# A change to a kernel

A Trainium2 kernel in Tile. Each change is traced through the code before it is run; then its result is given, and at the end why.

## The inputs

From the reference program:

~~~python
D_MODEL = 1024
BATCH = 1
SEQ = 512
DEPTH = 2
BRANCH_W = D_MODEL // 2
N_BRANCHES = 3
POOL_WINDOWS = (2, 4, 8, 16)
POOL_GROUPS = 4
POOL_GROUP_W = BRANCH_W // POOL_GROUPS
RET_HEADS = 4
RET_HEAD_DIM = BRANCH_W // RET_HEADS
RET_CHUNK = 128
ROPE_BASE = 10000.0
RWKV_HEAD_DIM = 64
RWKV_HEADS = BRANCH_W // RWKV_HEAD_DIM
RWKV_W_LORA = 64
RWKV_A_LORA = 64
RWKV_SHIFT_W = 3 * BRANCH_W + RWKV_W_LORA + RWKV_A_LORA
IN_SPLIT_SIZES = (BRANCH_W, BRANCH_W, BRANCH_W, BRANCH_W, BRANCH_W, BRANCH_W,
                  RWKV_SHIFT_W, BRANCH_W, N_BRANCHES * D_MODEL)
D_IN = sum(IN_SPLIT_SIZES)
NORM_EPS = 1e-6
RET_NORM_EPS = 1e-5
RWKV_NORM_EPS = 64e-5
D_MIX = D_MODEL
HEAD_DIM = 64
D_SC = D_MIX // 4
D_ATT = D_MIX // 2
D_CC = D_MIX // 4
N_Q_HEADS = D_ATT // HEAD_DIM
N_KV_HEADS = 2
GQA_GROUP = N_Q_HEADS // N_KV_HEADS
SC_WIDTH = 3
CC_WIDTH = 31
WINDOW = 128
BLOCK = 128
ROPE_THETA = 10000.0
D_FF = 2816
LN_EPS = 1e-5
ALPHA = (2.0 * DEPTH) ** 0.25
def setup_inputs(seed=0):
    out = dict(first_inputs(seed))
    for name, value in second_inputs(seed + 1).items():
        if name != "x":
            out[name + "_2"] = value
    return out
def setup_inputs(seed=0):
    import zlib
    import numpy as np
    out = dict(_drawn_inputs(seed))
    spreads = {}
    factors = {'b_ada': 4.332,
     'pool_scale': 3.501,
     'ret_norm_g': 6.714,
     'rwkv_w2': 7.247,
     'rwkv_a0': 7.234,
     'rwkv_k_k': 4.161,
     'rwkv_k_a': 4.036,
     'rwkv_ln_w': 6.194,
     'rwkv_ln_b': 40.415,
     'attn_sink_2': 8.0,
     'cc_conv_b_2': 8.0,
     'cc_ln_g_2': 8.0,
     'cc_ln_b_2': 8.0}
    for name, (base, spread) in spreads.items():
        noise = np.random.default_rng([zlib.crc32(name.encode()), seed]).standard_normal(out[name].shape)
        drawn = base * np.exp(spread * noise) if base else spread * noise
        out[name] = __import__('jax').numpy.asarray(drawn.astype(out[name].dtype))
    for name, factor in factors.items():
        out[name] = (out[name] * factor).astype(out[name].dtype)
    return out
~~~

## The kernel

This version passes the check below. Parts that the changes do not touch are left out, as marked.

~~~python
import math
from contextlib import ExitStack
import numpy as np
import concourse.bass as bass
import concourse.tile as tile
from concourse import mybir
from concourse._compat import with_exitstack
F32 = mybir.dt.float32
F32R = mybir.dt.float32r
I32 = mybir.dt.int32
AF = mybir.ActivationFunctionType
ALU = mybir.AluOpType
AX = mybir.AxisListType
PSUM = bass.MemoryType.PSUM
DRAM = bass.MemoryType.DRAM
P = 128
T = 512
NT = T // P
D = 1024
KD = D // P
DEPTH = 2
W = 512
DFF = 2816
NFF = DFF // 256
U = 1024
C = 64
NCH = T // C
RET_HEADS = 4
ALPHA = (2.0 * DEPTH) ** 0.25
DECAY_HALF = -0.5 * math.exp(-0.5)
_SIZES1 = dict(pool_u=512, pool_g=512, q=512, k=512, v=512, ret_g=512, rw_r=512, rw_wl=64,
               rw_k=512, rw_v=512, rw_al=64, rw_g=512, gates=3072)
_OFF1 = {}
_o = 0
# ... lines 35 to 44 left out
def _fm_pair(w, col):
    c = w[:, col:col + 256].reshape(2, 4, P, 256).transpose(0, 2, 1, 3)
    return list(c.reshape(2, P, U))
def _tm(w, col, rows):
    wt = w.reshape(-1, P, w.shape[1])
    return [np.concatenate([wt[r][:, col:col + 512] for r in rr], axis=1) for rr in rows]
def _pack_weights(inp):
    units = []
    pairs8 = [(0, 1), (2, 3), (4, 5), (6, 7)]
    for l in range(DEPTH):
        w = inp["w_in"][l]
        for n in ("rw_r", "rw_k", "rw_v"):
            for j in range(2):
                units += _fm_pair(w, _OFF1[n] + 256 * j)
        wa = np.concatenate([w[:, _OFF1["rw_wl"]:][:, :64], w[:, _OFF1["rw_al"]:][:, :64]], axis=1)
        units.append(wa.reshape(8, P, P).transpose(1, 0, 2).reshape(P, U))
        for n in T1_PARTS:
            if n in ("q", "k", "v"):
                units += _tm(w, _OFF1[n], pairs8)
            else:
                for j in range(2):
                    units += _fm_pair(w, _OFF1[n] + 256 * j)
        def gates(n, j):
            return _fm_pair(w, _OFF1["gates"] + n * D + 256 * j)
        def branch(n, j):
            b = inp["w_branch"][l, n][:, 256 * j:256 * (j + 1)]
            return [b.reshape(4, P, 256).transpose(1, 0, 2).reshape(P, U)]
        for n in range(2):
            for j in range(4):
                units += gates(n, j)
        for n in range(2):
            for j in range(4):
                units += branch(n, j)
        for j in range(4):
            units += gates(2, j) + branch(2, j)
        for hf in range(2):
            units += _tm(inp["w_out"][l], 512 * hf, pairs8)
    for l in range(DEPTH):
        for f in (1, 2):
            if f == 2:
                w = inp["w_in_2"][l]
                units += _fm_pair(w, _OFF2["cc_g"]) + _fm_pair(w, _OFF2["cc_a"])
                units += _tm(w, _OFF2["q"], pairs8)
                units += _fm_pair(w, _OFF2["kv"])
                for n in ("sc_c", "sc_h", "sc_b"):
                    units += _fm_pair(w, _OFF2[n])
                for hf in range(2):
                    units += _tm(inp["w_out_2"][l], 512 * hf, [(0, 1), (6, 7), (2, 3), (4, 5)])
            gu = inp[f"ffn{f}_w_gu_2"][l]
            for j in range(NFF):
                units += _fm_pair(gu, 256 * j) + _fm_pair(gu, DFF + 256 * j)
            dn = inp[f"ffn{f}_w_down_2"][l]
            for hf in range(2):
                units += _tm(dn, 512 * hf, [(2 * i, 2 * i + 1) for i in range(DFF // 256)])
    return np.stack(units)
def _cols(v):
    return np.ascontiguousarray(np.asarray(v).reshape(-1, P).T)
V1 = {}
V2 = {}
def _pack_vectors(inp):
    out1, out2 = [], []
    for l in range(DEPTH):
        mu = inp["rwkv_shift_mu"][l]
        r, wl, k, v, al = np.split(mu, (512, 576, 1088, 1600))
        parts = [("mu", np.concatenate([r, k, v, wl, al])), ("w0", inp["rwkv_w0"][l]), ("a0", inp["rwkv_a0"][l]),
                 ("k_k", inp["rwkv_k_k"][l]), ("k_a", inp["rwkv_k_a"][l]), ("r_k", inp["rwkv_r_k"][l].reshape(-1)),
                 ("ln_w", inp["rwkv_ln_w"][l]), ("ln_b", inp["rwkv_ln_b"][l]),
                 ("ret_g", inp["ret_norm_g"][l]), ("pool_s", inp["pool_scale"][l])]
        cols, o = [], 0
        for n, a in parts:
            c = _cols(a)
            V1[n] = (o, c.shape[1])
# ... lines 117 to 120 left out
        sw = inp["sc_conv_w_2"][l]
        parts = [("ccw", cw.reshape(31, 2, P).transpose(2, 1, 0).reshape(P, 62)),
                 ("scw", sw.reshape(3, 2, P).transpose(2, 1, 0).reshape(P, 6)),
                 ("ccb", _cols(inp["cc_conv_b_2"][l])), ("ccg", _cols(inp["cc_ln_g_2"][l])),
                 ("ccn", _cols(inp["cc_ln_b_2"][l]))]
        cols, o = [], 0
        for n, c in parts:
            V2[n] = (o, c.shape[1])
            o += c.shape[1]
# ... lines 130 to 134 left out
C2 = {}
def _build(parts, where):
    cols, o = [], 0
    for n, a in parts:
        a = np.asarray(a, np.float32).reshape(P, -1)
        where[n] = (o, a.shape[1])
        o += a.shape[1]
        cols.append(a)
    return np.ascontiguousarray(np.concatenate(cols, axis=1))
def _constants():
# ... lines 145 to 149 left out
    def upper(s):
        return ((r // (2 * s)) == (c // (2 * s))) & ((r // s) % 2 == 0) & ((c // s) % 2 == 1)
# ... lines 152 to 156 left out
    def bd(m):
        return np.concatenate([m & (r // 64 == 0), m & (r // 64 == 1)], axis=1)
# ... lines 159 to 164 left out
    fix = np.ones((P, 4, 16), f)
    for g, w in enumerate((2, 4, 8, 16)):
        fix[:, g, :] = w / np.minimum(np.arange(16) + 1, w)
    c1 = _build([
# ... lines 169 to 200 left out
class Model:
    def __init__(self, ctx, tc, I, out):
        self.tc, self.nc, self.I, self.out = tc, tc.nc, I, out
        self.unit = 0
        self.serial = 0
        self.g = ctx.enter_context(tc.tile_pool(name="g", bufs=1))
        self.ps = ctx.enter_context(tc.tile_pool(name="ps", bufs=1, space=PSUM))
        self.dr = ctx.enter_context(tc.tile_pool(name="dr", bufs=1, space=DRAM))
        nc = self.nc
        c0 = self.g.tile([P, I["c0"].shape[1]], F32, tag="c0", name="c0")
        nc.sync.dma_start(out=c0, in_=I["c0"])
        self.ident = c0[:, 0:P]
        self.cm = self.g.tile([P, 8], F32, tag="cm", name="cm")
# ... lines 214 to 217 left out
    def nm(self, s):
        self.serial += 1
        return f"{s}_{self.serial}"
    def s8(self, name, dt=F32, shape=None):
        return self.pool.tile(shape or [P, 4, 512], dt, tag="s8", name=self.nm(name), bufs=self.nslots)
    def s8x(self, name, dt=F32, shape=None):
        return self.g.tile(shape or [P, 4, 512], dt, tag="x", name=self.nm(name), bufs=2)
    def sm(self, name, shape, tag, bufs=2, dt=F32, pool=None):
        return (pool or self.pool).tile(shape, dt, tag=tag, name=self.nm(name), bufs=bufs)
    def t2k(self, name, shape=None):
        return self.g.tile(shape or [P, 512], F32, tag="t2k", name=self.nm(name), bufs=3)
    def acc(self):
        return self.ps.tile([P, 512], F32, tag="acc", name=self.nm("acc"), bufs=4)
    def ms(self, shape=None):
        return self.ps.tile(shape or [P, 512], F32, tag="ms", name=self.nm("ms"), bufs=4)
    def raw(self, src):
        t = self.g.tile([P, U], F32, tag="raw", name=self.nm("raw"), bufs=3)
        self.nc.sync.dma_start(out=t, in_=src)
        return t
    def wunit(self):
        nc = self.nc
        raw = self.raw(self.I["wp"][self.unit])
        self.unit += 1
        hi = self.g.tile([P, U], F32R, tag="whi", name=self.nm("whi"), bufs=4)
        lo = self.g.tile([P, U], F32R, tag="wlo", name=self.nm("wlo"), bufs=4)
        nc.scalar.activation(out=hi, in_=raw, func=AF.Copy)
        nc.vector.tensor_tensor(out=lo, in0=raw, in1=hi.bitcast(F32), op=ALU.subtract)
        return hi, lo
    def mm(self, out, lhsT, rhs, start=True, stop=True):
        self.nc.tensor.matmul(out, lhsT=lhsT, rhs=rhs, start=start, stop=stop)
    def mm3(self, out, a, b, start, stop):
        self.mm(out, a[0], b[0], start, False)
        self.mm(out, a[0], b[1], False, False)
        self.mm(out, a[1], b[0], False, stop)
    def fm(self, units, m, xT, width=256, ktiles=8):
        ps = self.acc()
        per = U // width
        for k in range(ktiles):
            hi, lo = units[k // per]
            c = (k % per) * width + m * P
            self.mm3(ps, (hi[:, c:c + P], lo[:, c:c + P]), (xT[0](k), xT[1](k)), k == 0, k == ktiles - 1)
        return ps
    def fm_pair(self, xT):
        u = [self.wunit() for _ in range(2)]
        for m in range(2):
            yield m, self.fm(u, m, xT)
    def tmg(self, xT, kts):
        accs = [self.acc() for _ in range(NT)]
        n = len(kts)
        for u in range(n // 2):
            hi, lo = self.wunit()
            for t in range(NT):
                for k in range(2):
                    kk = kts[2 * u + k]
                    a = (xT[0](kk)[:, t * P:(t + 1) * P], xT[1](kk)[:, t * P:(t + 1) * P])
                    b = (hi[:, k * 512:(k + 1) * 512], lo[:, k * 512:(k + 1) * 512])
                    self.mm3(accs[t], a, b, u == 0 and k == 0, 2 * u + k == n - 1)
        return accs
    def tt(self, out, a, b, op, eng=None):
        (eng or self.nc.vector).tensor_tensor(out=out, in0=a, in1=b, op=op)
    def stt(self, out, a, s, b, op0, op1):
        self.nc.vector.scalar_tensor_tensor(out=out, in0=a, scalar=s, in1=b, op0=op0, op1=op1)
    def ts(self, out, a, s1, s2, op0, op1=None, eng=None):
        kw = {} if op1 is None else {"op1": op1}
        (eng or self.nc.vector).tensor_scalar(out=out, in0=a, scalar1=s1, scalar2=s2, op0=op0, **kw)
    def act(self, out, a, func=AF.Copy, **kw):
        self.nc.scalar.activation(out=out, in_=a, func=func, **kw)
    def split(self, hi, lo, src):
        self.act(hi, src)
        self.tt(lo, src, hi.bitcast(F32), ALU.subtract)
    def new_T(self):
        return [self.s8("xh", F32R) for _ in range(2)], [self.s8("xl", F32R) for _ in range(2)]
    def transpose_split(self, hl, src, t):
        hi, lo = hl
        sl = slice(t * P, (t + 1) * P)
        for f in range(2):
            ps = self.ms([P, 4, P])
            for k in range(4):
                self.nc.tensor.transpose(ps[:, k, :], src[:, (f * 4 + k) * P:(f * 4 + k + 1) * P], self.ident)
            self.split(hi[f][:, :, sl], lo[f][:, :, sl], ps)
    @staticmethod
    def kget(hl):
        return tuple((lambda k, h=h: h[k // 4][:, k % 4, :]) for h in hl)
    def rsqrt(self, out, var, eps, mul=None):
        nc = self.nc
        n = out.shape[1]
        e = self.cm[:, self.cmi[eps]:self.cmi[eps] + 1]
        h = self.cm[:, 0:1]
        if n > 1:
            e = e.to_broadcast([P, n])
            h = h.to_broadcast([P, n])
        nc.gpsimd.tensor_tensor(out=out, in0=var, in1=e, op=ALU.add)
        nc.gpsimd.tensor_tensor(out=out, in0=out, in1=h, op=ALU.pow)
    def block1(self, x, layers=range(DEPTH)):
        nc, I = self.nc, self.I
        with ExitStack() as st:
            self.pool = st.enter_context(self.tc.tile_pool(name="p1", bufs=1))
            self.nslots = 15
            c1 = self.pool.tile([P, I["c1"].shape[1]], F32, tag="c1", name="c1")
            nc.sync.dma_start(out=c1, in_=I["c1"])
            self.k1 = lambda n: c1[:, C1[n][0]:C1[n][0] + C1[n][1]]
            self.cr = self.pool.tile([P, 352], F32R, tag="cr", name="cr")
# ... lines 320 to 332 left out
            for l in layers:
                more = (lambda: self.ada(l + 1)) if l + 1 in layers else (lambda: None)
                x, mods = self.layer1(x, l, mods, spill, more)
                if l + 1 in layers:
                    spill = self.dr.tile([T, D], F32, tag="xs", name=self.nm("xs"))
# ... lines 338 to 344 left out
    def load_x(self, src):
        x = []
        for a in range(NT // 2):
            X = self.s8x("x", shape=[P, 2, D])
            for b in range(2):
                t = 2 * a + b
                self.nc.sync.dma_start(out=X[:, b, :], in_=src[t * P:(t + 1) * P, :])
                x.append(X[:, b, :])
        return x
    def rms(self, x):
        nc = self.nc
        st = self.sm("st", [P, 2, 6], "st", 4)
        mv = self.sm("mv", [P, 2], "mv", 4)
        rs = self.sm("rs", [P, 1], "rs", 4)
        for hf in range(2):
            nc.vector.bn_stats(out=st[:, hf, :], in_=x[:, hf * 512:(hf + 1) * 512])
        nc.vector.bn_aggr(out=mv, in_=st)
        self.stt(mv[:, 1:2], mv[:, 0:1], mv[:, 0:1], mv[:, 1:2], ALU.mult, ALU.add)
        self.rsqrt(rs, mv[:, 1:2], 1e-6)
        return rs
    def ada(self, l):
        ab = self.s8("ab", shape=[P, 2, D])
        self.modulation(l, ((1, ab[:, 0, :]), (0, ab[:, 1, :])))
        return ab
    def ada_gate(self, l):
        gate = self.sm("gate", [P, D], "gate", 1)
        self.modulation(l, ((2, gate),))
        return gate
    def modulation(self, l, parts):
        nc, I = self.nc, self.I
        for q, dst in parts:
            for k in range(KD):
                r = self.raw(I["w_ada"][l, k * P:(k + 1) * P, q * D:(q + 1) * D])
                if k == 0:
                    self.ts(dst, r, self.csum[:, 0:1], None, ALU.mult)
                else:
                    self.stt(dst, r, self.csum[:, k:k + 1], dst, ALU.mult, ALU.add)
            r = self.g.tile([P, U], F32, tag="raw", name=self.nm("raw"), bufs=3)
            nc.sync.dma_start(out=r[0:1, :], in_=I["b_ada"][l:l + 1, q * D:(q + 1) * D])
            self.tt(dst[0:1, :], dst[0:1, :], r[0:1, :], ALU.add)
            if q == 1:
                r = self.raw(I["norm_g"][l].partition_broadcast(P))
            for hf in range(2):
                s = slice(hf * 512, (hf + 1) * 512)
                ps = self.ms()
                self.mm(ps, self.k1("ones"), dst[:, s])
                if q == 1:
                    self.stt(dst[:, s], ps, 1.0, r[:, s], ALU.add, ALU.mult)
                else:
                    self.act(dst[:, s], ps, AF.Copy, scale=1.0 if q == 0 else 0.5)
    def rotary_tables(self):
        nc = self.nc
# ... lines 397 to 404 left out
        two_pi = 2.0 * math.pi
        parts, rest = [], two_pi
        for bits in (6, 14, 22):
            c = math.floor(rest * 2.0 ** bits) / 2.0 ** bits
            parts.append(c)
            rest -= c
        parts.append(float(np.float32(rest)))
        magic = 1.5 * 2.0 ** 23
        for i, quarter in ((0, 0.25), (1, 0.0)):
            self.ts(n, ang, 1.0 / two_pi, quarter, ALU.mult, ALU.add)
            self.ts(n, n, magic, magic, ALU.add, ALU.subtract)
            src = ang
            for c in parts:
                self.stt(r, n, -c, src, ALU.mult, ALU.add)
                src = r
            if i == 0:
                self.ts(r, r, float(np.float32(math.pi / 2)), None, ALU.add)
# ... lines 422 to 424 left out
    def layer1(self, x, l, mods, spill, more):
        nc, I = self.nc, self.I
        ab = mods
        n1 = I["v1"].shape[2]
        v1 = self.sm("v1", [P, n1], "v1", 1)
        nc.sync.dma_start(out=v1, in_=I["v1"][l])
        vec = lambda n: v1[:, V1[n][0]:V1[n][0] + V1[n][1]]
        d1 = self.sm("d1", [P, 37], "d1", 1)
        der, o = {}, 0
        for n, src, a, b in (("omu", "mu", -1.0, 1.0), ("w0", "w0", 0.5, 0.0), ("a0", "a0", 0.5, 0.0),
                             ("ka", "k_a", 0.5, 0.0), ("ka1", "k_a", -0.5, 1.0), ("ps", "pool_s", 0.5, 0.0),
                             ("rg", "ret_g", 0.5, 0.0)):
            w = V1[src][1]
            der[n] = d1[:, o:o + w]
            self.ts(der[n], vec(src), a, b, ALU.mult, ALU.add)
            o += w
        hl = self.new_T()
        for t in range(NT):
            rs = self.rms(x[t])
            h = self.g.tile([P, U], F32, tag="raw", name=self.nm("h"), bufs=3)
            self.stt(h, x[t], rs, ab[:, 0, :], ALU.mult, ALU.mult)
            self.tt(h, h, ab[:, 1, :], ALU.add)
            self.transpose_split(hl, h, t)
        xT = self.kget(hl)
        rw = self.rwkv_front(l, xT, vec, der)
        self.rwkv_chunks(rw)
        yF = self.rwkv_norm(rw, vec)
        far = {}
        for n in T1_PARTS:
            tm = n in ("q", "k", "v")
            far[n] = self.dr.tile([T, 512] if tm else [P, 4, 512], F32, tag="far_" + n, name=self.nm("far"), bufs=2)
            if tm:
                for t, ps in enumerate(self.tmg(xT, list(range(8)))):
                    s = self.t2k("st")
                    self.act(s, ps)
                    nc.sync.dma_start(out=far[n][t * P:(t + 1) * P, :], in_=s)
            else:
                for j in range(2):
                    for m, ps in self.fm_pair(xT):
                        s = self.t2k("st")
                        if n == "pool_u":
                            self.act(s, ps)
                        else:
                            self.act(s, ps, AF.Tanh, scale=0.5)
                            self.stt(s, s, 1.0, ps, ALU.add, ALU.mult)
                        nc.sync.dma_start(out=far[n][:, 2 * j + m, :], in_=s)
        gate = self.ada_gate(l)
        op = self.pool_mixer(l, far, vec, der)
        orr = self.rwkv_gate(yF, rw, far)
        ort = self.retention(far, der)
        mods = more()
        tg = [[self.s8("mg") for _ in range(2)] for _ in range(2)]
        merged = tg[0]
        for i in range(2):
            for j in range(4):
                for m, ps in self.fm_pair(xT):
                    d = 2 * j + m
                    self.act(tg[i][d // 4][:, d % 4, :], ps, AF.Tanh, scale=0.5)
        for i, o in enumerate((op, ort)):
            oT = tuple((lambda k, z=z: z[:, k, :]) for z in o)
            for j in range(4):
                ub = [self.wunit()]
                for m in range(2):
                    d = 2 * j + m
                    ps = self.fm(ub, m, oT, ktiles=4)
                    dst = tg[i][d // 4][:, d % 4, :]
                    self.stt(dst, dst, 1.0, ps, ALU.add, ALU.mult)
                    if i:
                        mg = merged[d // 4][:, d % 4, :]
                        self.tt(mg, mg, dst, ALU.add, eng=nc.gpsimd)
        oT = tuple((lambda k, z=z: z[:, k, :]) for z in orr)
        for j in range(4):
            ug = [self.wunit() for _ in range(2)]
            ub = [self.wunit()]
            for m in range(2):
                d = 2 * j + m
                pg = self.fm(ug, m, xT)
                t_ = self.t2k("gt")
                self.act(t_, pg, AF.Tanh, scale=0.5)
                pb = self.fm(ub, m, oT, ktiles=4)
                self.stt(t_, t_, 1.0, pb, ALU.add, ALU.mult)
                mg = merged[d // 4][:, d % 4, :]
                self.tt(mg, mg, t_, ALU.add)
        hm = self.new_T()
        for f in range(2):
            for k in range(4):
                self.split(hm[0][f][:, k, :], hm[1][f][:, k, :], merged[f][:, k, :])
        mT = self.kget(hm)
        x = self.load_x(I["x"] if spill is None else spill)
        for hf in range(2):
            accs = self.tmg(mT, list(range(8)))
            s = slice(hf * 512, (hf + 1) * 512)
            for t in range(NT):
                y = self.t2k("y")
                self.tt(y, accs[t], gate[:, s], ALU.mult)
                self.tt(x[t][:, s], x[t][:, s], y, ALU.add)
        return x, mods
    def pool_mixer(self, l, far, vec, der):
        nc = self.nc
        g = nc.gpsimd
        u = self.s8("pu")
        sg = self.s8("pg")
        nc.sync.dma_start(out=u, in_=far["pool_u"])
        nc.sync.dma_start(out=sg, in_=far["pool_g"])
        pw = self.g.tile([P, 4, P], F32, tag="raw", name=self.nm("pw"), bufs=3)
        nc.sync.dma_start(out=pw, in_=self.I["pool_w"][l].rearrange("g c d -> c g d"))
        hi, lo = self.s8("ph", F32R), self.s8("pl", F32R)
        fix = self.k1("fix").rearrange("p (g c) -> p g c", g=4)
        for i, w in enumerate((2, 4, 8, 16)):
            cur = u[:, i, :]
            s = 1
            while s < w:
                nxt = self.t2k("pt")
                self.tt(nxt[:, s:], cur[:, s:], cur[:, :T - s], ALU.add, eng=g)
                g.tensor_copy(out=nxt[:, :s], in_=cur[:, :s])
                cur, s = nxt, 2 * s
            self.tt(cur[:, :16], cur[:, :16], fix[:, i, :], ALU.mult, eng=g)
            self.stt(cur, cur, 1.0 / w, u[:, i, :], ALU.mult, ALU.subtract)
            ps = self.ms()
            self.mm(ps, pw[:, i, :], cur)
            self.stt(u[:, i, :], ps, der["ps"][:, i:i + 1], sg[:, i, :], ALU.mult, ALU.mult)
            self.split(hi[:, i, :], lo[:, i, :], u[:, i, :])
        return hi, lo
    def retention(self, far, der):
        nc = self.nc
        g = nc.gpsimd
        sg = self.s8("rg")
        nc.sync.dma_start(out=sg, in_=far["ret_g"])
        for h in range(4):
            self.ts(sg[:, h, :], sg[:, h, :], der["rg"][:, h:h + 1], None, ALU.mult)
        hi, lo = self.s8("th", F32R), self.s8("tl", F32R)
        state = self.s8("R")
        R = None
        b4 = lambda a: a.unsqueeze(2).to_broadcast([P, 4, P])
        v4 = lambda a: a.rearrange("p (h d) -> p h d", h=4)
        for t in range(NT):
            rows = slice(t * P, (t + 1) * P)
            io = self.s8("qkv")
            wk = self.s8("wk")
            wq = self.s8("wq")
            for i, n in enumerate(("q", "k", "v")):
                nc.sync.dma_start(out=io[:, i, :], in_=far[n][rows, :])
            cos = self.rot[:, 0, t, :].unsqueeze(1).to_broadcast([P, 4, 64])
            sin = self.rot[:, 1, t, :].unsqueeze(1).to_broadcast([P, 4, 64])
            for i in range(2):
                src = io[:, i, :].rearrange("p (h s d) -> p h s d", h=4, s=2)
                dst = wk[:, i, :].rearrange("p (h s d) -> p h s d", h=4, s=2)
                a = wk[:, 2, 0:256].rearrange("p (h d) -> p h d", h=4)
                b = wk[:, 2, 256:512].rearrange("p (h d) -> p h d", h=4)
                for z in range(2):
                    self.tt(a, src[:, :, z, :], cos, ALU.mult, eng=g)
                    self.tt(b, src[:, :, 1 - z, :], sin, ALU.mult, eng=g)
                    self.tt(dst[:, :, z, :], a, b, ALU.subtract if z == 0 else ALU.add, eng=g)
            kh = v4(wk[:, 3, :])
            self.tt(kh, v4(wk[:, 1, :]), b4(self.k1("gk")), ALU.mult)
            qT, kT, sT, on = (v4(wq[:, i, :]) for i in range(4))
            for src, dst in ((wk[:, 0, :], qT), (wk[:, 3, :], kT)):
                ps = self.ms([P, 4, P])
                for h in range(4):
                    nc.tensor.transpose(ps[:, h, :], src[:, h * P:(h + 1) * P], self.ident)
                self.act(dst, ps)
            ps = self.ms([P, 4, P])
            for h in range(4):
# ... lines 588 to 595 left out
            if t < NT - 1:
                pk = self.ms([P, 4, P])
                for h in range(4):
                    self.mm(pk[:, h, :], kh[:, h, :], v[:, h, :])
                new = v4(state[:, t % 2, :])
                gc = b4(self.k1("gc"))
                if R is None:
                    self.tt(new, pk, gc, ALU.mult)
                else:
                    self.tt(new, R, pk, ALU.add)
                    self.tt(new, new, gc, ALU.mult)
                R = new
            st = self.sm("rst", [P, 4, 6], "rst", 2)
            mv = self.sm("rmv", [P, 4, 2], "rmv", 2)
            rs = self.sm("rrs", [P, 4], "rrs", 2)
            for h in range(4):
                nc.vector.bn_stats(out=st[:, h, :], in_=po[:, h, :])
                nc.vector.bn_aggr(out=mv[:, h, :], in_=st[:, h, :])
            self.tt(rs, mv[:, :, 1], self.k1("gq2"), ALU.mult, eng=g)
            self.rsqrt(rs, rs, 1e-5)
            self.tt(rs, rs, self.k1("gq"), ALU.mult, eng=g)
            for h in range(4):
                self.ts(on[:, h, :], po[:, h, :], mv[:, h, 0:1], rs[:, h:h + 1], ALU.subtract, ALU.mult)
            ps = self.ms([P, 4, P])
            for h in range(4):
                nc.tensor.transpose(ps[:, h, :], on[:, h, :], self.ident)
            self.tt(sg[:, :, rows], ps, sg[:, :, rows], ALU.mult)
            self.split(hi[:, :, rows], lo[:, :, rows], sg[:, :, rows])
        return hi, lo
    def rwkv_front(self, l, xT, vec, der):
        nc, I = self.nc, self.I
        g = nc.gpsimd
        w2 = self.s8("w2", shape=[P, 2, 512])
        g.memset(w2[64:128, 0, :], 0.0)
        g.memset(w2[0:64, 1, :], 0.0)
        nc.sync.dma_start(out=w2[0:64, 0, :], in_=I["w2"][l])
        nc.sync.dma_start(out=w2[64:128, 1, :], in_=I["a2"][l])
        def shifted(dst, ps, i):
            self.act(dst, ps, AF.Identity, scale=der["omu"][:, i:i + 1], bias=0.0)
            self.stt(dst[:, 1:], ps[:, :T - 1], vec("mu")[:, i:i + 1], dst[:, 1:], ALU.mult, ALU.add)
        r, k, v = (self.s8(n) for n in ("r", "k", "v"))
        for i, dst in enumerate((r, k, v)):
            for j in range(2):
                for m, ps in self.fm_pair(xT):
                    shifted(dst[:, 2 * j + m, :], ps, 4 * i + 2 * j + m)
        wa = self.t2k("wa")
        shifted(wa, self.fm([self.wunit()], 0, xT, width=P), 12)
        self.act(wa[0:64, :], wa[0:64, :], AF.Tanh)
        ld, ta, kk, t1 = (self.s8(n) for n in ("ld", "ta", "kk", "t1"))
        for i, (dst, b) in enumerate(((ld, "w0"), (ta, "a0"))):
            for j in range(4):
                ps = self.ms()
                self.mm(ps, w2[:, i, j * P:(j + 1) * P], wa)
                self.act(dst[:, j, :], ps, AF.Tanh, scale=0.5, bias=der[b][:, j:j + 1])
        self.ts(ld, ld, DECAY_HALF, DECAY_HALF, ALU.mult, ALU.add)
        zero = self.cm[:, 5:6].to_broadcast([P, C])
# ... lines 652 to 655 left out
        for j in range(4):
            self.ts(kk[:, j, :], k[:, j, :], vec("k_k")[:, j:j + 1], None, ALU.mult)
            self.tt(t1[:, j, :], kk[:, j, :], kk[:, j, :], ALU.mult, eng=g)
        ps = self.ms()
        pr = ps[:, 0:32].rearrange("p (t h) -> p t h", t=NT)
# ... lines 661 to 673 left out
        for j in range(4):
            self.ts(t1[:, j, :], ta[:, j, :], der["ka"][:, j:j + 1], der["ka1"][:, j:j + 1], ALU.mult, ALU.add)
            self.tt(k[:, j, :], k[:, j, :], t1[:, j, :], ALU.mult)
            self.ts(ta[:, j, :], ta[:, j, :], 0.5, 0.5, ALU.mult, ALU.add)
            self.tt(ta[:, j, :], ta[:, j, :], kk[:, j, :], ALU.mult)
        bvd = self.dr.tile([P, 4, 512], F32, tag="bv", name=self.nm("bv"), bufs=2)
        for j in range(4):
            self.stt(t1[:, j, :], r[:, j, :], vec("r_k")[:, j:j + 1], k[:, j, :], ALU.mult, ALU.mult)
            ps = self.ms()
            self.mm(ps, self.k1("bd64"), t1[:, j, :])
# ... lines 684 to 689 left out
        for c in range(NCH):
            n = (c + 1) % NCH
            ps = self.ms([P, 4, P])
            for j in range(4):
                src = v[:, j, c * C:c * C + P] if n else wrap[:, j, :]
                nc.tensor.transpose(ps[:, j, :], src, self.ident)
            self.act(vs[0:64, c], ps[0:64, :, 0:64])
            nc.vector.tensor_copy(out=vs[64:128, n], in_=ps[64:128, :, 64:128])
        pe = self.s8("pe")
        pc = self.sm("pc", [P, 4, NCH], "pc", 1)
        self.act(pe, ld, AF.Exp)
        self.act(ld, ld, AF.Exp, scale=-1.0)
        nc.vector.tensor_copy(out=pc, in_=pe.rearrange("p j (c t) -> p j c t", c=NCH)[:, :, :, C - 1])
        ar = [self.s8x("ar", shape=[P, 2, 2, T]) for _ in range(2)]
        vw = lambda z: z.rearrange("p j (c t) -> p (j c) t", t=C)
        for i in range(2):
            js = slice(2 * i, 2 * i + 2)
            a, kv, pv = vw(ar[i][:, 0]), vw(kk[:, js, :]), vw(pe[:, js, :])
            self.stt(a[:, :, 1:], kv[:, :, 1:], -1.0, pv[:, :, :C - 1], ALU.mult, ALU.mult)
            self.ts(a[:, :, 0:1], kv[:, :, 0:1], -1.0, None, ALU.mult)
            self.tt(ar[i][:, 1], r[:, js, :], pe[:, js, :], ALU.mult, eng=g)
        bk = [self.s8("bk", shape=[P, 2, 2, T]) for _ in range(2)]
        for i in range(2):
            js = slice(2 * i, 2 * i + 2)
            self.tt(bk[i][:, 0], ta[:, js, :], ld[:, js, :], ALU.mult)
            self.tt(bk[i][:, 1], k[:, js, :], ld[:, js, :], ALU.mult, eng=g)
        return dict(ar=ar, bk=bk, vs=vs, pc=pc, bvd=bvd)
    def rwkv_chunks(self, rw):
        nc = self.nc
        g = nc.gpsimd
        ar, bk, vs, pc = rw["ar"], rw["bk"], rw["vs"], rw["pc"]
        k1 = self.k1
        bc4 = lambda m, a, b: m.rearrange("p (a b) -> p a b", a=a).unsqueeze(1).to_broadcast([P, 4, a, b])
        flat = lambda z: z.rearrange("p a b -> p (a b)")
        S = [flat(self.s8("S")) for _ in range(2)]
        R = [flat(self.s8("R")) for _ in range(2)]
        K = flat(self.s8("K"))
        A, B = (flat(self.s8(n, F32R)) for n in ("A", "B"))
        J = self.sm("J", [P, 512], "J", 1)
        v4 = lambda z, *d: z.rearrange("p (j a b) -> p j a b", j=4, a=d[0], b=d[1])
        v3 = lambda z, n=64: z.rearrange("p (j a) -> p j a", j=4, a=n)
        up = lambda z, n: z.unsqueeze(2).to_broadcast([P, z.shape[1], n, z.shape[2]])
        bkbd = v4(K[:, 0:1024], 2, P)
        lst, lt, X, SA = (v3(K[:, 1024 + 256 * i:1280 + 256 * i]) for i in range(4))
# ... lines 734 to 751 left out
        for c in range(NCH):
# ... lines 753 to 783 left out
            self.tt(llo, lf, lhi.bitcast(F32), ALU.subtract)
            def level(s, src):
                m = A[:, 1024 + (s % 2) * 512:1536 + (s % 2) * 512]
                self.tt(v4(m, 2, 64), up(src, 2), bc4(lev[:, s, :], 2, 64), ALU.mult, eng=g)
                return v3(m, P)
            for s in range(5):
# ... lines 790 to 803 left out
            self.tt(v4(utb, 4, 32), up(uf, 4), b32, ALU.mult)
            for i, z in enumerate((uf, ut)):
                self.tt(v4(u0[:, 256 * i:256 * i + 256], 2, 32), up(z, 2), d64, ALU.mult)
            m = level(5, lst)
# ... lines 808 to 829 left out
            self.tt(v4(R[c % 2][:, 1536:2048], 2, 64), up(ps, 2), b64, ALU.mult)
            mat = lambda i, j: a3[:, j, i].rearrange("p a b -> p (a b)")
            V = vs[:, c]
            px = self.ms([P, 4, 64])
# ... lines 834 to 859 left out
            self.act(V, py)
    def rwkv_norm(self, rw, vec):
        nc = self.nc
        g = nc.gpsimd
        yF = self.s8("yF")
        sqs = self.s8("sq", shape=[P, 2, 16, 64])
        for hf in range(2):
            y = rw["vs"][:, 4 * hf:4 * hf + 4].rearrange("p c j v -> p (c j) v")
            b16 = lambda z: z.unsqueeze(2).to_broadcast([P, 16, 64])
            mean = self.sm("ym", [P, 16], "ym", 2)
            var = self.sm("yv", [P, 16], "yv", 2)
            sq = sqs[:, hf]
            nc.vector.tensor_reduce(out=mean, in_=y, axis=AX.X, op=ALU.add)
            self.ts(mean, mean, 1.0 / 64, None, ALU.mult)
            self.tt(y, y, b16(mean), ALU.subtract)
            self.tt(sq, y, y, ALU.mult)
            nc.vector.tensor_reduce(out=var, in_=sq, axis=AX.X, op=ALU.add)
            self.ts(var, var, 1.0 / 64, None, ALU.mult)
            self.rsqrt(var, var, 64e-5)
            yb = self.s8("yb", shape=[P, 16, P])
            g.memset(yb[0:64, :, 64:128], 0.0)
            g.memset(yb[64:128, :, 0:64], 0.0)
            for z in range(2):
                rows = slice(64 * z, 64 * z + 64)
                self.tt(yb[rows, :, rows], y[rows], var[rows].unsqueeze(2).to_broadcast([64, 16, 64]), ALU.mult)
            for i in range(2):
                ps = self.ms([P, 2, 256])
                for jj in range(2):
                    for c in range(4):
                        self.mm(ps[:, jj, c * 64:(c + 1) * 64], yb[:, 4 * c + 2 * i + jj, :], self.k1("ist64"))
                for jj in range(2):
                    j = 2 * i + jj
                    self.act(yF[:, j, hf * 256:(hf + 1) * 256], ps[:, jj, :], AF.Identity,
                             scale=vec("ln_w")[:, j:j + 1], bias=vec("ln_b")[:, j:j + 1])
        return yF
    def rwkv_gate(self, yF, rw, far):
        nc = self.nc
        bv, sg = self.s8("bvl"), self.s8("wg")
        nc.sync.dma_start(out=bv, in_=rw["bvd"])
        nc.sync.dma_start(out=sg, in_=far["rw_g"])
        hi, lo = self.s8("wh", F32R), self.s8("wl", F32R)
        for j in range(4):
            y = yF[:, j, :]
            self.tt(y, y, bv[:, j, :], ALU.add)
            self.stt(y, y, 0.5, sg[:, j, :], ALU.mult, ALU.mult)
            self.split(hi[:, j, :], lo[:, j, :], y)
        return hi, lo
    def block2(self, x, layers=range(DEPTH)):
        nc, I = self.nc, self.I
        with ExitStack() as st:
            self.pool = st.enter_context(self.tc.tile_pool(name="p2", bufs=1))
            self.nslots = 15
            c2 = self.pool.tile([P, I["c2"].shape[1]], F32, tag="c2", name="c2")
            nc.sync.dma_start(out=c2, in_=I["c2"])
            o, n = C2["rope"]
            self.rope = c2[:, o:o + n].rearrange("p (s t d) -> p s t d", s=2, t=NT)
            o, n = C2["band"]
            self.band = c2[:, o:o + n]
            for l in layers:
                self.ffn(x, l, 1, "ln1")
                self.mixer(x, l)
                self.ffn(x, l, 2, "ln3")
            for t in range(NT):
                nc.sync.dma_start(out=self.out[t * P:(t + 1) * P, :], in_=x[t])
    def norm_rows(self, name, l):
        g = self.sm("g", [P, D], "rowg", 1)
        b = self.sm("b", [P, D], "rowb", 1)
        self.nc.sync.dma_start(out=g, in_=self.I[name + "_g"][l].partition_broadcast(P))
        self.nc.sync.dma_start(out=b, in_=self.I[name + "_b"][l].partition_broadcast(P))
        return g, b
    def layer_norm(self, x, gb, eps):
        nc = self.nc
        st = self.sm("st", [P, 2, 6], "st", 4)
        mv = self.sm("mv", [P, 2], "mv", 4)
        rs = self.sm("rs", [P, 1], "rs", 4)
        for hf in range(2):
            nc.vector.bn_stats(out=st[:, hf, :], in_=x[:, hf * 512:(hf + 1) * 512])
        nc.vector.bn_aggr(out=mv, in_=st)
        self.rsqrt(rs, mv[:, 1:2], eps)
        self.stt(x, x, mv[:, 0:1], gb[0], ALU.subtract, ALU.mult)
        self.stt(x, x, rs, gb[1], ALU.mult, ALU.add)
    def ffn(self, x, l, f, norm):
        gb = self.norm_rows(norm, l)
# ... lines 943 to 947 left out
        for j in range(NFF):
            ug = [self.wunit() for _ in range(2)]
            uu = [self.wunit() for _ in range(2)]
            h = self.s8("h", F32R, [P, 2, 2, 512])
            for m in range(2):
                pg = self.fm(ug, m, xT)
                sg = self.t2k("sg")
                self.act(sg, pg, AF.Silu)
                pu = self.fm(uu, m, xT)
                hf = self.t2k("hf")
                self.tt(hf, pu, sg, ALU.mult)
                self.split(h[:, 0, m, :], h[:, 1, m, :], hf)
            hs.append(h)
        hT = tuple((lambda k, i=i: hs[k // 2][:, i, k % 2, :]) for i in range(2))
        for hf in range(2):
            accs = self.tmg(hT, list(range(2 * NFF)))
            for t in range(NT):
                xs = x[t][:, hf * 512:(hf + 1) * 512]
                self.stt(xs, xs, 2 * ALPHA, accs[t], ALU.mult, ALU.add)
        for t in range(NT):
            self.layer_norm(x[t], gb, 4e-5)
    def mixer(self, x, l):
# ... lines 970 to 973 left out
        nc.sync.dma_start(out=v2, in_=self.I["v2"][l])
        vec = lambda n: v2[:, V2[n][0]:V2[n][0] + V2[n][1]]
        hv = self.sm("hv", [P, 68], "hv", 1)
        cw, hg, hb = hv[:, 0:62], hv[:, 62:64], hv[:, 64:66]
        self.ts(cw, vec("ccw"), 0.5, None, ALU.mult)
        self.ts(hg, vec("ccg"), 0.5, None, ALU.mult)
        self.ts(hb, vec("ccn"), 0.5, None, ALU.mult)
        sink = self.sm("sink", [P, 2, 8], "sink", 1)
        nc.sync.dma_start(out=sink[:, 0, :], in_=self.I["sink"][l].partition_broadcast(P))
# ... lines 983 to 987 left out
        up = self.s8("up", shape=[P, 2, T + 30])
        nc.gpsimd.memset(up[:, :, 0:15], 0.0)
        nc.gpsimd.memset(up[:, :, T + 15:T + 30], 0.0)
        tg = []
        for m, ps in self.fm_pair(xT):
            t_ = self.t2k("tg")
            self.act(t_, ps, AF.Tanh, scale=0.5)
            tg.append(t_)
        for m, ps in self.fm_pair(xT):
            self.stt(up[:, m, 15:T + 15], tg[m], 1.0, ps, ALU.add, ALU.mult)
        qs = self.s8("qs")
        for t, ps in enumerate(self.tmg(xT, list(range(8)))):
            self.act(qs[:, t, :], ps, AF.Copy, scale=0.125)
        kv = self.s8("kv", shape=[P, NT, 256])
        u = [self.wunit() for _ in range(2)]
        for t in range(NT):
            ps = self.acc()
            for k in range(8):
                hi, lo = u[k // 4]
                c = slice((k % 4) * 256, (k % 4) * 256 + 256)
                self.mm3(ps[:, 0:256], (xT[0](k)[:, t * P:(t + 1) * P], xT[1](k)[:, t * P:(t + 1) * P]),
                         (hi[:, c], lo[:, c]), k == 0, k == 7)
            self.act(kv[:, t, :], ps[:, 0:256])
        ya = [self.s8("ya", F32R) for _ in range(2)]
        yo = [self.s8("yo", F32R) for _ in range(2)]
        self.attention(qs, kv, sink, ya)
        sc = self.s8("sc", shape=[P, 2, T + 2])
        nc.gpsimd.memset(sc[:, :, 0:1], 0.0)
        nc.gpsimd.memset(sc[:, :, T + 1:T + 2], 0.0)
        for m, ps in self.fm_pair(xT):
            self.act(sc[:, m, 1:T + 1], ps)
        for m, ps in self.fm_pair(xT):
            self.tt(sc[:, m, 1:T + 1], sc[:, m, 1:T + 1], ps, ALU.mult)
        cv = self.s8("cv", shape=[P, 4, 512])
        w = vec("scw")
        for m, ps in self.fm_pair(xT):
            a = cv[:, m, :]
            self.ts(a, sc[:, m, 0:T], w[:, 3 * m:3 * m + 1], None, ALU.mult)
            for i in (1, 2):
                self.stt(a, sc[:, m, i:i + T], w[:, 3 * m + i:3 * m + i + 1], a, ALU.mult, ALU.add)
            self.tt(a, a, ps, ALU.mult)
            self.split(yo[0][:, m, :], yo[1][:, m, :], a)
        b = vec("ccb")
        for m in range(2):
# ... lines 1032 to 1067 left out
    def attention(self, qs, kv, sink, ya):
# ... lines 1069 to 1073 left out
        kT = kt[:, 1, :]
        def rotate(src, dst, t, heads):
            cos = self.rope[:, 0, t, :].unsqueeze(1).to_broadcast([P, heads, 32])
            sin = self.rope[:, 1, t, :].unsqueeze(1).to_broadcast([P, heads, 32])
            x1, x2 = src
            a = self.sm("ra", [P, heads, 32], "ra", 2)
            b = self.sm("rb", [P, heads, 32], "rb", 2)
            for i in range(2):
                self.tt(a, x1 if i == 0 else x2, cos, ALU.mult)
                self.tt(b, x2 if i == 0 else x1, sin, ALU.mult)
                v = (lambda z: z) if len(dst[i].shape) == 3 else (lambda z: z.rearrange("p (a b) d -> p a b d", a=2))
                self.tt(dst[i], v(a), v(b), ALU.subtract if i == 0 else ALU.add)
# ... lines 1086 to 1092 left out
        ps = self.ms()
# ... lines 1094 to 1149 left out
def hybrid_stack_kernel(ctx, tc, I, out):
    m = Model(ctx, tc, I, out)
    x = m.block1(m.load_x(I["x"]))
    m.block2(x)
def kernel(**inputs):
# ... lines 1155 to 1158 left out
    I = {}
    for n, a in arrays.items():
        I[n] = nc.dram_tensor("in_" + n, a.shape, mybir.dt.from_np(a.dtype), kind="ExternalInput").ap()
    out = nc.dram_tensor("out_0", (T, D), F32, kind="ExternalOutput").ap()
# ... lines 1163 to 1167 left out
~~~

## The check

Each version is built for the chip and then run in the instruction-level simulator with its race detector on. The run must end, and the outputs must be finite and agree with the reference within bounds. A version can fail by a data race, a semaphore race, a deadlock, NaN or inf, wrong values, a read of memory that it has not written, or a refusal by the build. The simulator fills memory that was never written with NaN and refuses most reads of bytes that still belong to an earlier tile. Tile gives a tile its slot at its first write; tiles of one tag take their slots in the order in which the code first writes them, while other ready work may be reordered; a deadlock over slots is found when the kernel is built.

## Change 1, to the kernel above

~~~diff
--- before.py
+++ after.py
@@ -468,10 +468,6 @@
                             self.act(s, ps, AF.Tanh, scale=0.5)
                             self.stt(s, s, 1.0, ps, ALU.add, ALU.mult)
                         nc.sync.dma_start(out=far[n][:, 2 * j + m, :], in_=s)
-        gate = self.ada_gate(l)
-        op = self.pool_mixer(l, far, vec, der)
-        orr = self.rwkv_gate(yF, rw, far)
-        ort = self.retention(far, der)
         mods = more()
         tg = [[self.s8("mg") for _ in range(2)] for _ in range(2)]
         merged = tg[0]
@@ -480,6 +476,11 @@
                 for m, ps in self.fm_pair(xT):
                     d = 2 * j + m
                     self.act(tg[i][d // 4][:, d % 4, :], ps, AF.Tanh, scale=0.5)
+        with self.tc.high_priority(offset=2000):
+            gate = self.ada_gate(l)
+            op = self.pool_mixer(l, far, vec, der)
+            orr = self.rwkv_gate(yF, rw, far)
+            ort = self.retention(far, der)
         for i, o in enumerate((op, ort)):
             oT = tuple((lambda k, z=z: z[:, k, :]) for z in o)
             for j in range(4):
~~~

### Trace

1. The diff has two hunks.
 - Hunk 1 removes `gate = self.ada_gate(l)`, `pool_mixer`, `rwkv_gate` and `retention` from before `mods = more()`.
 - Hunk 2 puts them back after the loop that fills `tg` with gate tanh values, inside `self.tc.high_priority(offset=2000)`.
 - Touched: tag "s8" (15 slots, `self.nslots = 15`), "raw" (3), "t2k" (3), "ms" (4), "rst", "rmv" and "rrs" (2 each), "gate" (1). No index or shape changes.

2. Weight order. `wunit` steps `self.unit`. The moved calls use `self.raw` or DMA, never `wunit`, so the gates(0), gates(1), branch(0), branch(1) order of `_pack_weights` still holds. Names: `gate`, `op`, `orr` and `ort` are first read after the block. `mods` does not depend on them. Both close.

3. Slots before the change, after the T1 loop. Held are `xh` x2 and `xl` x2 (4, read until `pg = self.fm(ug, m, xT)`) and `yF` (1).
 - `pool_mixer` leaves `ph`, `pl`.
 - `rwkv_gate` leaves `wh`, `wl` and frees `yF`. That gives 4+2+2 = 8.
 - Retention adds `rg`, `R`, `th`, `tl` (12) and `qkv`, `wk`, `wq` per trip: 15 exactly.
 - Afterwards 10 remain; `ab` from `more()` and four `mg` make 15 again. The passing order is tight twice.

4. Slots after the change, layer 0. `l + 1 in layers`, so `more()` runs `ada(1)`, which writes one s8 tile `ab` that layer 1 reads. Before the moved block the holders are xT 4, `yF` 1, `ab` 1, `mg` 4 = 10. `pool_mixer` adds `pu`, `pg`, `ph`, `pl`: 14, falling to 12.

5. `rwkv_gate`: `bvl` 13, `wg` 14, `wh` 15, and `wl` is the sixteenth. Does it stop here? The adds and products for j = 1..3 touch only `yF`, `bvl` and `wg`, not `wl`, so they may go ahead and release `bvl` after `self.tt(y, y, bv[:, j, :], ALU.add)` at j = 3. `wl` can take that slot. No certain cycle at this place. After it: xT 4, `ab` 1, `mg` 4, `op` 2, `orr` 2 = 13.

6. Retention, t = 0. First writes in code order: `rg` 14, `qkv` 15, `wk` 16. Can something be freed by later code? Branch 0 reads `op` only, its four units fit the whi/wlo rotation, and its `stt` writes existing `mg`. So `op` may finish early, leaving 11 held. Then `rg` 12, `qkv` 13, `wk` 14, `wq` 15.

7. Rest of t = 0. `new` is the first write of `R`. The `pk` matmuls read `kh` (in `wk`) and `v` without needing `R`. The lines defining `v` and `po` are partly left out; at the most favourable, `qkv` and `wk` free there. `R` and `th` take those slots. `wq` frees after the transposes of `on`, and `tl` takes it. Held: 11 + `rg`, `R`, `th`, `tl` = 15.

8. t = 1 needs `io = self.s8("qkv")` at its first DMA. Which of the fifteen can go?
 - `rg`, `R`, `th`, `tl` are read or written in trips 1 to 3.
 - `ab` waits for layer 1.
 - The four `mg` wait for the branch sums.
 - xT and `orr` wait for the last loop. Could that loop run ahead? Its units come after branch(1)'s four, which fill the four `whi` slots and are consumed only by matmuls on `ort`, that is, on the finished `th` and `tl`. So no gates(2) unit can be written before retention ends.
 
 Every release needs retention to end, and retention needs a slot: a cycle. Even with `ab` absent (layer 1) 14 are held: `qkv` fits, while `wk` does not.

9. Does `high_priority` break it? Tiles of one tag are first written in code order, and `mg` and `ab` are now written before `pu` in code, so a priority cannot place the moved tiles ahead of them. Even the release of `op` in step 6 was the generous reading; without it the stop comes at `wk` in trip 0.

10. Other tags. "raw": `pw` is read by matmuls in `pool_mixer` and then released. "t2k": `pt` rotates as before. "gate" has one buffer, read at the layer's end by `y`. PSUM "ms" tiles are evacuated at once, apart from `po` in retention, which is still to be read when `pk` is filled. None of these fails first.

11. Weighing: moving four `mg` and `ab` ahead of retention raises its need from 15 to at least 18 in steady trips, with no release outside the cycle. The forecast is a deadlock over s8 slots, found at the build, before any value could be wrong.

Verdict before the run: it deadlocks (chance of passing: 5 in 100).

### Result

The version deadlocked.

~~~text
DeadlockException: Deadlock detected!
Tile whi_714_4869 (needed by I-4871, InstActivation from kernel.py::243) is waiting for a slot of tag 'whi' of pool 'g' (bufs=4); all of that tag's slots are held by whi_694_4725, whi_699_4761, whi_704_4797, whi_709_4833.
Tile raw_728_4969 (needed by I-4970, InstDMACopy from kernel.py::235) is waiting for a slot of tag 'raw' of pool 'g' (bufs=3); all of that tag's slots are held by raw_713_4867, raw_716_4873, raw_719_4879.
Tile qkv_638_4354 (needed by I-4357, InstDMACopy from kernel.py::567) is waiting for a slot of tag 's8' of pool 'p1' (bufs=15); all of that tag's slots are held by R_625_4278, ab_495_3563, mg_519_3632, mg_520_3633, mg_521_3634, mg_522_3635, rg_622_4270, th_623_4276, tl_624_4277, wh_620_4252, wl_621_4253, xh_37_199, xh_38_200, xl_39_201, xl_40_202.
If the tiles on a line above must be live at the same time, raise bufs= for their tag or give some of them another tag.
  line 1164, in kernel: with tile.TileContext(nc) as tc:
~~~

## Trying a fix

Step 8 found this fault: the message's fifteen s8 holders are `xh`/`xl` 4, `wh`/`wl` 2, `rg`, `R`, `th`, `tl`, `ab_495` and `mg_519` to `mg_522`, while `qkv_638` waits. Three slots must go: `ab` after the branches, and two `mg` into tag "x", idle between `ar` and `load_x`.

~~~diff
--- before.py
+++ after.py
@@ -469,6 +469,5 @@
                             self.stt(s, s, 1.0, ps, ALU.add, ALU.mult)
                         nc.sync.dma_start(out=far[n][:, 2 * j + m, :], in_=s)
-        mods = more()
-        tg = [[self.s8("mg") for _ in range(2)] for _ in range(2)]
+        tg = [[self.s8("mg") for _ in range(2)], [self.s8x("mg") for _ in range(2)]]
         merged = tg[0]
         for i in range(2):
@@ -494,4 +493,5 @@
                         mg = merged[d // 4][:, d % 4, :]
                         self.tt(mg, mg, dst, ALU.add, eng=nc.gpsimd)
+        mods = more()
         oT = tuple((lambda k, z=z: z[:, k, :]) for z in orr)
         for j in range(4):
~~~

Retention now meets xT 4, `mg` 2 and `orr` 2. Its `rg`, `R`, `th`, `tl`, `qkv`, `wk` and `wq` make exactly 15. This needs branch 0 to release `op` early, as the holder list shows it did. With `more()` later, its "raw" tiles cannot block those branch units. No space is added, and `load_x` waits only for branch 1. The zero margin and the left-out lines are the remaining risk. Chance of passing: 88 in 100.

The patched version passed the check.

The pass confirms that retention fits its fifteen slots and that branch 0 releases `op` early enough; the patched version was not run on a chip. It cures the fault and keeps the gate tanh loop ahead of the mixers. It gives up the early `more()`, so the code builds the next layer's `ab` only after both branch loops. Neither edit was tested alone, and no slot is spare at retention's peak.

## Why change 1 failed

The rule that decides: all of a tag's slots are held, and no holder can be released until the waiting tile has its slot. A last reader that merely comes later in the code is not enough, since branch 0 comes later and still releases `ph` and `pl`. Before the change, `retention` ran ahead of `more()` and of `tg`, so its worst trip needed 8 tiles held from before, 4 of its own that last and 3 for the trip: 15, with none to spare. After the change `ab` and the four `mg` are held as well, so even with `ph` and `pl` released 11 are held from before. With the 4 that last they fill all 15 slots, and `qkv` of trip 1 gets none.

On a chip. The build stops while the instructions are being ordered, so no program exists and nothing reaches a chip.

The trace in hindsight. The forecast was right, and step 8 decided it. Steps 5 to 8 hold. The message settles step 5's doubt, since `wl` did get its slot, and step 6's generous reading, since `ph` and `pl` are absent from the holders. It also bears out step 8 on "whi": four units held, a fifth waiting. Step 7 rested on the left-out lines around `po` and `v`; the result agrees with it. The passing run of the patched version, which still needs `op` to leave early, supports the count of 15. Step 8's count for layer 1, 14 held with `wk` failing, was never reached. Step 10's claim that "ms" tiles are evacuated at once leans partly on left-out lines.

To carry over. When a block that allocates tiles is moved past other allocations of the same tag, add up the holders at the block's worst loop trip, and ask of each holder whether its last reader needs the block's own result, either directly or through slots of another tag, as the last readers of `xh`, `xl`, `wh` and `wl` do here through "whi".
